# Two-plane moving operand for the weight-stationary projections, with the PSUM pools and their evacuation rearranged

A Trainium2 kernel in Tile, reviewed for correctness before it was run.

## The reference

~~~python
import math
import jax, jax.numpy as jnp
from jax import lax
import numpy as np
D_MODEL = 1024
BATCH = 1
SEQ = 256
DEPTH = 2
D_FF = 2816
D_POOL = 256
POOL_WINDOWS = (2, 4, 8, 16)
POOL_GROUP = D_POOL // len(POOL_WINDOWS)
D_CONV = 256
CONV_WIDTH = 3
NA_HEADS = 8
NA_HEAD_DIM = 64
D_NA = NA_HEADS * NA_HEAD_DIM
D_MIX = D_POOL + D_CONV + D_NA
GRID_W = 64
NA_ROWS = 8
NA_COLS = 16
D_IN = D_POOL + 3 * D_CONV + 3 * D_NA
ALPHA = (2.0 * DEPTH) ** 0.25
BETA = (8.0 * DEPTH) ** -0.25
LN_EPS = 1e-5
NEG_INF = -1e30
kernel_name = "hybrid_pool_conv_natten_encoder"
def layer_norm(x, g, b):
    xf = x.astype(jnp.float32)
    mu = jnp.mean(xf, axis=-1, keepdims=True)
    var = jnp.mean(jnp.square(xf - mu), axis=-1, keepdims=True)
    y = (xf - mu) * lax.rsqrt(var + LN_EPS)
    return (y * g.astype(jnp.float32) + b.astype(jnp.float32)).astype(x.dtype)
def swiglu(x, w_gate, w_up, w_down):
    return (jax.nn.silu(x @ w_gate) * (x @ w_up)) @ w_down
def pool_mixer(u, pool_w, pool_scale):
    bsz, s, _ = u.shape
    ng = len(POOL_WINDOWS)
    uf = u.astype(jnp.float32).reshape(bsz, s, ng, POOL_GROUP)
    cs = jnp.concatenate([jnp.zeros((bsz, 1, ng, POOL_GROUP), jnp.float32),
                          jnp.cumsum(uf, axis=1)], axis=1)
    t = jnp.arange(s)
    outs = []
    for g, w in enumerate(POOL_WINDOWS):
        lo = jnp.clip(t - w // 2, 0, s)
        hi = jnp.clip(t - w // 2 + w, 0, s)
        cnt = (hi - lo).astype(jnp.float32)[None, :, None]
        mean = (cs[:, hi, g] - cs[:, lo, g]) / cnt
        outs.append(mean - uf[:, :, g])
    p = jnp.stack(outs, axis=2).astype(u.dtype)
    y = jnp.einsum('bsgc,gcd->bsgd', p, pool_w) * pool_scale.reshape(ng, POOL_GROUP)
    return y.reshape(bsz, s, D_POOL)
def gated_conv_mixer(gate_b, gate_c, h, conv_w):
    z = gate_c * h
    zp = jnp.pad(z, ((0, 0), (1, 1), (0, 0)))
    y = conv_w[0] * zp[:, :-2] + conv_w[1] * zp[:, 1:-1] + conv_w[2] * zp[:, 2:]
    return gate_b * y
def neighbourhood_attention(q, k, v, rpb):
    bsz, s, _ = q.shape
    rows = s // GRID_W
    kr = min(NA_ROWS, rows)
    shp = (bsz, rows, GRID_W, NA_HEADS, NA_HEAD_DIM)
    q, k, v = q.reshape(shp), k.reshape(shp), v.reshape(shp)
    r = jnp.arange(rows)
    row_start = jnp.clip(r - kr // 2, 0, rows - kr)
    row_idx = row_start[:, None] + jnp.arange(kr)[None, :]
    kb = k[:, row_idx]
    vb = v[:, row_idx]
    c = jnp.arange(GRID_W)
    col_start = jnp.clip(c - NA_COLS // 2, 0, GRID_W - NA_COLS)
    col_valid = (c[None, :] >= col_start[:, None]) & (c[None, :] < col_start[:, None] + NA_COLS)
    dr = row_idx - r[:, None] + (NA_ROWS - 1)
    dc = jnp.clip(c[None, :] - c[:, None], -(NA_COLS - 1), NA_COLS - 1) + (NA_COLS - 1)
    bias = rpb[:, dr[:, None, :, None], dc[None, :, None, :]]
    scores = jnp.einsum('brqhd,brikhd->bhrqik', q, kb).astype(jnp.float32) * (NA_HEAD_DIM ** -0.5)
    scores = scores + bias.astype(jnp.float32)
    scores = jnp.where(col_valid[:, None, :], scores, NEG_INF)
    p = jax.nn.softmax(scores, axis=(-2, -1)).astype(v.dtype)
    o = jnp.einsum('bhrqik,brikhd->brqhd', p, vb)
    return o.reshape(bsz, s, D_NA)
def setup_inputs(seed: int = 0) -> dict:
    key = jax.random.key(seed)
    ks = jax.random.split(key, 16)
    L, D, F = DEPTH, D_MODEL, D_FF
    nrm = lambda k, shp: jax.random.normal(k, shp, jnp.float32)
    x = nrm(ks[0], (BATCH, SEQ, D))
    ffn1_w_gate = nrm(ks[1], (L, D, F)) * D ** -0.5
    ffn1_w_up = nrm(ks[2], (L, D, F)) * D ** -0.5
    ffn1_w_down = nrm(ks[3], (L, F, D)) * (BETA * F ** -0.5)
    ffn2_w_gate = nrm(ks[4], (L, D, F)) * D ** -0.5
    ffn2_w_up = nrm(ks[5], (L, D, F)) * D ** -0.5
    ffn2_w_down = nrm(ks[6], (L, F, D)) * (BETA * F ** -0.5)
    col_scale = jnp.concatenate([
        jnp.ones((D_POOL + 2 * D_CONV,), jnp.float32),
        jnp.full((D_CONV,), BETA, jnp.float32),
        jnp.ones((2 * D_NA,), jnp.float32),
        jnp.full((D_NA,), BETA, jnp.float32)])
    w_in = nrm(ks[7], (L, D, D_IN)) * D ** -0.5 * col_scale
    pool_w = nrm(ks[8], (L, len(POOL_WINDOWS), POOL_GROUP, POOL_GROUP)) * POOL_GROUP ** -0.5
    pool_scale = 1.0 + 0.1 * nrm(ks[9], (L, D_POOL))
    conv_w = nrm(ks[10], (L, CONV_WIDTH, D_CONV)) * CONV_WIDTH ** -0.5
    rpb = 0.02 * nrm(ks[11], (L, NA_HEADS, 2 * NA_ROWS - 1, 2 * NA_COLS - 1))
    w_out = nrm(ks[12], (L, D_MIX, D)) * (BETA * D_MIX ** -0.5)
    ln_g = 1.0 + 0.05 * nrm(ks[13], (L, 3, D))
    ln_b = 0.02 * nrm(ks[14], (L, 3, D))
    return {"x": x,
            "ffn1_w_gate": ffn1_w_gate, "ffn1_w_up": ffn1_w_up, "ffn1_w_down": ffn1_w_down,
            "ffn2_w_gate": ffn2_w_gate, "ffn2_w_up": ffn2_w_up, "ffn2_w_down": ffn2_w_down,
            "w_in": w_in, "pool_w": pool_w, "pool_scale": pool_scale, "conv_w": conv_w,
            "rpb": rpb, "w_out": w_out, "ln_g": ln_g, "ln_b": ln_b}
def reference(x, ffn1_w_gate, ffn1_w_up, ffn1_w_down, ffn2_w_gate, ffn2_w_up, ffn2_w_down,
              w_in, pool_w, pool_scale, conv_w, rpb, w_out, ln_g, ln_b):
    splits = np.cumsum([D_POOL, D_CONV, D_CONV, D_CONV, D_NA, D_NA])
    for l in range(DEPTH):
        x = layer_norm(ALPHA * x + 0.5 * swiglu(x, ffn1_w_gate[l], ffn1_w_up[l], ffn1_w_down[l]),
                       ln_g[l, 0], ln_b[l, 0])
        proj = x @ w_in[l]
        u, gb, gc, h, q, k, v = jnp.split(proj, splits, axis=-1)
        y_a = pool_mixer(u, pool_w[l], pool_scale[l])
        y_b = gated_conv_mixer(gb, gc, h, conv_w[l])
        y_c = neighbourhood_attention(q, k, v, rpb[l])
        y = jnp.concatenate([y_a, y_b, y_c], axis=-1) @ w_out[l]
        x = layer_norm(ALPHA * x + y, ln_g[l, 1], ln_b[l, 1])
        x = layer_norm(ALPHA * x + 0.5 * swiglu(x, ffn2_w_gate[l], ffn2_w_up[l], ffn2_w_down[l]),
                       ln_g[l, 2], ln_b[l, 2])
    return x
_drawn_inputs = setup_inputs
def setup_inputs(seed=0):
    import zlib
    import numpy as np
    out = dict(_drawn_inputs(seed))
    spreads = {}
    factors = {'pool_scale': 2.667, 'rpb': 64.0}
    for name, (base, spread) in spreads.items():
        noise = np.random.default_rng([zlib.crc32(name.encode()), seed]).standard_normal(out[name].shape)
        drawn = base * np.exp(spread * noise) if base else spread * noise
        out[name] = __import__('jax').numpy.asarray(drawn.astype(out[name].dtype))
    for name, factor in factors.items():
        out[name] = (out[name] * factor).astype(out[name].dtype)
    return out
~~~

## The kernel before

This version passed the check below.

~~~python
import math
from contextlib import ExitStack
import concourse.bass as bass
import concourse.tile as tile
from concourse import mybir
from concourse.masks import make_identity
from concourse._compat import with_exitstack
F32 = mybir.dt.float32
F32R = mybir.dt.float32r
AF = mybir.ActivationFunctionType
ALU = mybir.AluOpType
AX = mybir.AxisListType
PSUM = bass.MemoryType.PSUM
P = 128
SEQ = 256
NT = SEQ // P
D = 1024
KC = D // P
DFF = 2816
DEPTH = 2
HEADS = 8
HD = 64
GRID = 64
ROWS = SEQ // GRID
NA_COLS = 16
WINDOWS = (2, 4, 8, 16)
PADL = 8
ALPHA = (2.0 * DEPTH) ** 0.25
EPS = 1e-5
NEG = -1e30
QB = GRID // 2
KW = QB + NA_COLS // 2
KOFF = GRID - KW
WIN = KW + NA_COLS // 2
TABW = WIN + QB - 1
TAB0 = QB - NA_COLS // 2
W_SLOTS = 24
RAW_SLOTS = 4
PZ = 4
ORDER = (0, 1, 4, 5, 6, 7, 2, 3)
_BACC = {"dynamic_dma_scratch_size": 1024}
X1_AT = 4
X1_TR = 3
LN_TR = (4.5, 7.2)
GB_AT = 14.0
H_TR = 4.1
U_TR = 2.6
POOL_AT = 16.0
A_S = 1.5
A_STEP = 0.8
A_NORM = 2.6
A_TR = 1.2
A_PV = 1.4
MM512 = 0.218
MM256 = 0.1095
class Pacer:
    def __init__(self, units, load):
        self.clock = 0.0
        self.hooks = []
        self.count = 0
        self.plan = units
        self.load = load
        self.next = 0
        self.live = {}
        self.limit = W_SLOTS // 2
        self.stop = len(units)
    def at(self, delay, tag, fn):
        self.hooks.append((self.clock + delay, self.count, tag, fn))
        self.count += 1
    def run(self, due):
        while True:
            found = sorted((h for h in self.hooks if due(h)), key=lambda h: (h[0], h[1]))
            if not found:
                return
            self.hooks.remove(found[0])
            found[0][3]()
    def step(self, us):
        self.clock += us
        self.run(lambda h: h[0] <= self.clock)
        self.pump(1)
    def need(self, tag):
        self.run(lambda h: h[2] == tag)
    def emit(self):
        key, src, shape = self.plan[self.next]
        self.next += 1
        self.live[key] = self.load(src, shape)
    def pump(self, most):
        while most and self.next < self.stop and len(self.live) < self.limit:
            self.emit()
            most -= 1
    def get(self, key):
        while key not in self.live:
            assert len(self.live) < self.limit, (key, list(self.live))
            self.emit()
        return self.live[key]
    def free(self, key):
        del self.live[key]
@with_exitstack
def encoder_kernel(
    ctx: ExitStack,
    tc: tile.TileContext,
    x, f1g, f1u, f1d, f2g, f2u, f2d,
    w_in, pool_w, pool_scale, conv_w, rpb, w_out, ln_g, ln_b,
    out,
):
    nc = tc.nc
    PE, ACT, DVE, POOL, SP = nc.tensor, nc.scalar, nc.vector, nc.gpsimd, nc.sync
    cp = ctx.enter_context(tc.tile_pool(name="cp", bufs=1))
    rawp = ctx.enter_context(tc.tile_pool(name="rawp", bufs=RAW_SLOTS))
    wp = ctx.enter_context(tc.tile_pool(name="wp", bufs=W_SLOTS))
    hp = ctx.enter_context(tc.tile_pool(name="hp", bufs=6))
    xp = ctx.enter_context(tc.tile_pool(name="xp", bufs=1))
    tp = ctx.enter_context(tc.tile_pool(name="tp", bufs=5))
    ap_ = ctx.enter_context(tc.tile_pool(name="ap", bufs=6))
    bp = ctx.enter_context(tc.tile_pool(name="bp", bufs=1))
    sp = ctx.enter_context(tc.tile_pool(name="sp", bufs=4))
    ps_acc = ctx.enter_context(tc.tile_pool(name="ps_acc", bufs=4, space=PSUM))
    ps_mm = ctx.enter_context(tc.tile_pool(name="ps_mm", bufs=4, space=PSUM))
    ctx.enter_context(tc.manual_schedule(engines={PE.engine, ACT.engine, DVE.engine, POOL.engine, SP.engine}))
    counter = [0]
    def nm(s):
        counter[0] += 1
        return f"{s}_{counter[0]}"
    def f32(t):
        return t.bitcast(F32)
    def dram(ap, offset, dims):
        return bass.AP(tensor=ap.tensor, offset=ap.offset + offset, ap=dims)
    def mirrored(v):
        dims = [list(d) for d in v.ap]
        step, n = dims[-1]
        dims[-1] = [-step, n]
        return bass.AP(tensor=v.tensor, offset=v.offset + (n - 1) * step, ap=dims)
    def halves(n):
        return [slice(i * n // 2, (i + 1) * n // 2) for i in range(2)]
    def bank(tag="mm"):
        pool = ps_mm if tag == "mm" else ps_acc
        return pool.tile([P, 512], F32, tag=tag, name=nm(tag))
    def unit_tiles(shape):
        raw = rawp.tile([P, 1024], F32, tag="raw", name=nm("raw"))
        hi = wp.tile([P, 1024], F32R, tag="w", name=nm("whi"))
        lo = wp.tile([P, 1024], F32R, tag="w", name=nm("wlo"))
        return [t.rearrange("p (a b) -> p a b", a=shape[0]) for t in (raw, hi, lo)]
    def split(raw, hi, lo):
        ACT.copy(hi, raw)
        DVE.tensor_tensor(lo, raw, f32(hi), ALU.subtract)
    def load(src, shape):
        raw, hi, lo = unit_tiles(shape)
        SP.dma_start(raw, src)
        split(raw, hi, lo)
        return hi, lo
    def col_units(key, w, c0, cols):
        k = 1024 // cols
        return [
            (
                (*key, i),
                w[i * k * P : (i + 1) * k * P, c0 : c0 + cols].rearrange("(k p) c -> p k c", p=P),
                (k, cols),
            )
            for i in range(KC // k)
        ]
    def row_unit(key, w, f):
        return [((*key, f), w[f * P : (f + 1) * P, :].rearrange("p (a b) -> p a b", a=2), (2, 512))]
    NCH = DFF // P
    NPAIR = NCH // 2
    TAIL = 3
    def behind(p):
        return [q for q in ([0, 1] if p == 2 else [p - 1]) if q < NPAIR - TAIL]
    def ffn_plan(key, wg, wu, wd):
        units = col_units((*key, "g", 0), wg, 0, 512) + col_units((*key, "u", 0), wu, 0, 512)
        for p in range(2, NPAIR):
            units += col_units((*key, "g", p), wg, p * 256, 256)
            units += col_units((*key, "u", p), wu, p * 256, 256)
            for q in behind(p):
                units += row_unit((*key, "d"), wd, 2 * q) + row_unit((*key, "d"), wd, 2 * q + 1)
        for f in range(2 * (NPAIR - TAIL), NCH):
            units += row_unit((*key, "d"), wd, f)
        return units
    PROJ = {"q0": 1024, "k0": 1536, "q1": 1280, "k1": 1792, "gc": 512, "h": 768}
    def mixer_plan(key, wi, wo):
        units = col_units((*key, "v"), wi, 2048, 512) + col_units((*key, "ug"), wi, 0, 512)
        for name, c0 in PROJ.items():
            units += col_units((*key, name), wi, c0, 256)
        for c in ORDER:
            units += row_unit((*key, "o"), wo, c)
        return units
    units, starts = [], [0]
    for l in range(DEPTH):
        for part in (
            ffn_plan((l, 0), f1g[l], f1u[l], f1d[l]),
            mixer_plan((l, 1), w_in[l], w_out[l]),
            ffn_plan((l, 2), f2g[l], f2u[l], f2d[l]),
        ):
            units += part
            starts.append(len(units))
    pc = Pacer(units, load)
    xs = [xp.tile([P, D], F32, tag=f"x{t}", name=nm("x")) for t in range(NT)]
    def load_x(t, h):
        SP.dma_start(xs[t][:, halves(D)[h]], x[0, t * P : (t + 1) * P, halves(D)[h]])
    key0, src0, shape0 = units[0]
    first = unit_tiles(shape0)
    for h in range(2):
        load_x(0, h)
        SP.dma_start(first[0][:, h], src0[:, h])
    ident = cp.tile([P, P], F32, tag="ident", name="ident")
    make_identity(nc, ident)
    half_t = cp.tile([P, 1], F32, tag="half", name="half_t")
    POOL.memset(half_t, -0.5)
    def new_xT():
        hi = xp.tile([P, KC, SEQ], F32R, tag="xhi", name=nm("xhi"))
        lo = xp.tile([P, KC, SEQ], F32R, tag="xlo", name=nm("xlo"))
        return hi, lo
    def transpose_x(t, half, xT):
        ts = slice(t * P, (t + 1) * P)
        tr = bank().rearrange("p (a b) -> p a b", a=4)
        for j in range(4):
            kc = half * 4 + j
            PE.transpose(tr[:, j, :], xs[t][:, kc * P : (kc + 1) * P], ident)
        ks = slice(half * 4, half * 4 + 4)
        ACT.copy(xT[0][:, ks, ts], tr)
        DVE.tensor_tensor(xT[1][:, ks, ts], tr, f32(xT[0][:, ks, ts]), ALU.subtract)
    def x_stat(ps, key, cols, t, xT, free):
        k = 1024 // cols
        ts = slice(t * P, (t + 1) * P)
        for i in range(KC // k):
            x_stat_unit(ps, key, i, cols, ts, xT)
            if free:
                pc.free((*key, i))
            if i < KC // k - 1:
                pc.step(3 * k * MM512)
    def x_stat_unit(ps, key, i, cols, ts, xT):
        k = 1024 // cols
        hi, lo = pc.get((*key, i))
        for j in range(k):
            kc = i * k + j
            PE.matmul(ps, xT[0][:, kc, ts], hi[:, j, :], start=(kc == 0), stop=False)
            PE.matmul(ps, xT[1][:, kc, ts], hi[:, j, :], start=False, stop=False)
            PE.matmul(ps, xT[0][:, kc, ts], lo[:, j, :], start=False, stop=(kc == KC - 1))
    def w_stat(ps, key, xT):
        for ft in range(2):
            c = slice(ft * P, (ft + 1) * P)
            for i in range(2):
                hi, lo = pc.get((*key, i))
                for j in range(4):
                    kc = i * 4 + j
                    o = ps[:, ft * SEQ : (ft + 1) * SEQ]
                    PE.matmul(o, hi[:, j, c], xT[0][:, kc, :], start=(kc == 0), stop=False)
                    PE.matmul(o, hi[:, j, c], xT[1][:, kc, :], start=False, stop=False)
                    PE.matmul(o, lo[:, j, c], xT[0][:, kc, :], start=False, stop=(kc == KC - 1))
                if ft == 1:
                    pc.free((*key, i))
                if ft == 0 or i == 0:
                    pc.step(12 * MM256)
    def r_stat(ps, key, act, t, n, first, last):
        hi, lo = pc.get(key)
        ts = slice(t * P, (t + 1) * P)
        PE.matmul(ps, act[0][:, ts], hi[:, n, :], start=first, stop=False)
        PE.matmul(ps, act[1][:, ts], hi[:, n, :], start=False, stop=False)
        PE.matmul(ps, act[0][:, ts], lo[:, n, :], start=False, stop=last)
    gbs = []
    def load_gb(l, i):
        g = xp.tile([P, D], F32, tag="lng", name=nm("lng"))
        b = xp.tile([P, D], F32, tag="lnb", name=nm("lnb"))
        SP.dma_start(g, dram(ln_g, (l * 3 + i) * D, [[0, P], [1, D]]))
        SP.dma_start(b, dram(ln_b, (l * 3 + i) * D, [[0, P], [1, D]]))
        gbs.append((g, b))
    hs = halves(D)
    def ln_stats(t, n, acc, stats):
        xt = xs[t][:, hs[n]]
        DVE.scalar_tensor_tensor(xt, xt, ALPHA, acc, ALU.mult, ALU.add)
        DVE.bn_stats(stats[:, n, :], xt)
    def ln_rest(t, stats, store):
        g, b = gbs[-1]
        xt = xs[t]
        mv = sp.tile([P, 2], F32, tag="mv", name=nm("mv"))
        rs = sp.tile([P, 1], F32, tag="rs", name=nm("rs"))
        DVE.bn_aggr(mv, stats.rearrange("p a b -> p (a b)"))
        POOL.tensor_scalar(rs, mv[:, 1:2], EPS, None, ALU.add)
        POOL.tensor_tensor(rs, rs, half_t, ALU.pow)
        for h in range(2):
            DVE.scalar_tensor_tensor(xt[:, hs[h]], xt[:, hs[h]], mv[:, 0:1], g[:, hs[h]], ALU.subtract, ALU.mult)
        for c in hs:
            DVE.scalar_tensor_tensor(xt[:, c], xt[:, c], rs[:, 0:1], b[:, c], ALU.mult, ALU.add)
            if store:
                SP.dma_start(out[0, t * P : (t + 1) * P, c], xt[:, c])
    def finish(keys, act, acc, last_key, next_gb, store, stop):
        nT = None if store else new_xT()
        for t in range(NT):
            stats = sp.tile([P, 2, 6], F32, tag="stats", name=nm("stats"))
            by_half = t == 0 or store
            if not by_half:
                pc.stop = stop
            for c in keys[:2] if by_half else keys:
                for n in range(2):
                    r_stat(acc[t][n], c, act(c), t, n, False, c == last_key)
                    if t == 1 and n == 1:
                        pc.free(c)
                    pc.step(3 * MM512)
            for n in range(2):
                for c in keys[2:] if by_half else ():
                    r_stat(acc[t][n], c, act(c), t, n, False, c == last_key)
                    if t == 1 and n == 1:
                        pc.free(c)
                    if n == 0 or c != last_key:
                        pc.step(3 * MM512)
                    else:
                        pc.clock += 3 * MM512
                ln_stats(t, n, acc[t][n], stats)
            ln_rest(t, stats, store)
            pc.stop = len(units)
            if not store:
                for h in range(2):
                    pc.at(LN_TR[t] + 0.6 * h, f"x{t}", lambda t=t, h=h: transpose_x(t, h, nT))
        if next_gb:
            pc.at(GB_AT, "gb", lambda: load_gb(*next_gb))
        return nT
    def new_h():
        return hp.tile([P, 2, 2, SEQ], F32R, tag="h", name=nm("hT"))
    def silu(gate):
        sg = tp.tile([P, 512], F32, tag="t", name=nm("sg"))
        ACT.activation(sg, gate, AF.Silu)
        return sg
    def gated(up, sg):
        hf = tp.tile([P, 512], F32, tag="t", name=nm("hf"))
        DVE.scalar_tensor_tensor(hf, up, 0.5, sg, ALU.mult, ALU.mult)
        return hf
    def ffn(key, xT, next_gb, stop, store=False):
        hts = {0: new_h(), 1: new_h()}
        def gated_transposed(t, gate, up):
            hf = gated(up, gate[0])
            def tr_():
                tr = bank().rearrange("p (a b) -> p a b", a=4)
                for j in range(4):
                    PE.transpose(tr[:, j, :], hf[:, j * P : (j + 1) * P], ident)
                ts = slice(t * P, (t + 1) * P)
                for q in range(2):
                    src = tr[:, 2 * q : 2 * q + 2, :]
                    ACT.copy(hts[q][:, 0, :, ts], src)
                    DVE.tensor_tensor(hts[q][:, 1, :, ts], src, f32(hts[q][:, 0, :, ts]), ALU.subtract)
            pc.at(H_TR, "h", tr_)
        gk, uk = (*key, "g", 0), (*key, "u", 0)
        if key == (0, 0):
            for h in range(2):
                transpose_x(0, h, xT)
                split(*[f[:, h] for f in first])
            pc.live[key0] = first[1:]
            pc.next = 1
            pc.pump(X1_AT - 1)
            for h in range(2):
                load_x(1, h)
            res = []
            for k in (gk, uk):
                ps = [bank() for _ in range(NT)]
                seq = [(i, t) for i in range(4) for t in range(NT)]
                if k is gk:
                    seq = [(i, 0) for i in range(X1_AT)] + [(i, 1) for i in range(X1_AT)] + seq[2 * X1_AT :]
                for at, (i, t) in enumerate(seq):
                    if k is gk and at == X1_TR:
                        for h in range(2):
                            transpose_x(1, h, xT)
                    x_stat_unit(ps[t], k, i, 512, slice(t * P, (t + 1) * P), xT)
                    if t == 1:
                        pc.free((*k, i))
                    if not (k is gk and t == 0 and i < X1_AT):
                        pc.step(6 * MM512)
                res.append([silu(p) for p in ps] if k is gk else ps)
            for t in range(NT):
                gated_transposed(t, (res[0][t],), res[1][t])
            pc.step(0)
        else:
            for t in range(NT):
                pc.need(f"x{t}")
                gate = bank()
                x_stat(gate, gk, 512, t, xT, t == 1)
                sg = silu(gate)
                pc.step(6 * MM512)
                up = bank()
                x_stat(up, uk, 512, t, xT, t == 1)
                gated_transposed(t, (sg,), up)
                pc.step(6 * MM512)
        acc = [[None, None], [None, None]]
        def act(k):
            f = k[-1]
            return [hts[f // 2][:, i, f % 2, :] for i in range(2)]
        for p in range(2, NPAIR):
            gate = bank()
            w_stat(gate, (*key, "g", p), xT)
            sg = silu(gate)
            pc.step(12 * MM256)
            up = bank()
            w_stat(up, (*key, "u", p), xT)
            hT = hts[p] = new_h()
            hf = gated(up, sg).rearrange("p (a b) -> p a b", a=2)
            ACT.copy(hT[:, 0], hf)
            DVE.tensor_tensor(hT[:, 1], hf, f32(hT[:, 0]), ALU.subtract)
            pc.step(12 * MM256)
            pc.need("h")
            for q in behind(p):
                for f in (2 * q, 2 * q + 1):
                    k = (*key, "d", f)
                    for t in range(NT):
                        for n in range(2):
                            if acc[t][n] is None:
                                acc[t][n] = bank("acc")
                            r_stat(acc[t][n], k, act(k), t, n, f == 0, False)
                        if t == 1:
                            pc.free(k)
                        pc.step(6 * MM512)
        keys = [(*key, "d", f) for f in range(2 * (NPAIR - TAIL), NCH)]
        return finish(keys, act, acc, keys[-1], next_gb, store, stop)
    consts = {}
    def setup():
        icnt = cp.tile([P, 2, SEQ], F32, tag="icnt", name="icnt")
        for g, w in enumerate(WINDOWS):
            ps_, j = (g % 2) * 64, g // 2
            region = icnt[ps_ : ps_ + 64, j, :]
            POOL.memset(region, 1.0 / w)
            for t in list(range(w // 2)) + list(range(SEQ - w // 2 + 1, SEQ)):
                cnt = min(t - w // 2 + w, SEQ) - max(t - w // 2, 0)
                POOL.memset(icnt[ps_ : ps_ + 64, j, t : t + 1], 1.0 / cnt)
        mask = cp.tile([P, 2, KW], F32, tag="mask", name="mask")
        POOL.memset(mask, 0.0)
        half = NA_COLS // 2
        for r in range(ROWS):
            for b in range(2):
                m = mask[r * QB : (r + 1) * QB, b, :]
                off = b * KOFF - b * QB - (QB - 1)
                low = m if b == 0 else m[:, 0 : GRID - NA_COLS - KOFF]
                n = low.shape[-1]
                POOL.affine_select(
                    out=low, in_=low, pattern=[[1, n]], compare_op=ALU.is_ge, fill=NEG,
                    base=off + half, channel_multiplier=1,
                )
                k0 = NA_COLS if b == 0 else 0
                high = m[:, k0:KW]
                POOL.affine_select(
                    out=high, in_=high, pattern=[[-1, KW - k0]], compare_op=ALU.is_ge, fill=NEG,
                    base=half - 1 - off - k0, channel_multiplier=-1,
                )
        pw = cp.tile([P, DEPTH, 2, P], F32, tag="pw", name="pw")
        POOL.memset(pw, 0.0)
        rows = cp.tile([16, P], F32, tag="rows", name="rows")
        for l in range(DEPTH):
            for e in range(2):
                for j in range(2):
                    SP.dma_start(
                        pw[e * 64 : (e + 1) * 64, l, j, e * 64 : (e + 1) * 64], pool_w[l, 2 * j + e, :, :]
                    )
        SP.dma_start(rows[0:12, :], conv_w.rearrange("l w (t p) -> (l w t) p", p=P))
        SP.dma_start(rows[12:16, :], pool_scale.rearrange("l (t p) -> (l t) p", p=P))
        cw = cp.tile([P, 16], F32, tag="cw", name="cw")
        def columns():
            trp = bank()[:, 0:16]
            PE.transpose(trp, rows, ident[0:16, 0:16])
            DVE.tensor_copy(cw, trp)
        pc.at(30, "cw", columns)
        tab = ap_.tile([P, 7 * TABW], F32, tag="a", name="tab")
        tabv = tab[0:16, :].rearrange("p (a b) -> p a b", a=7)
        POOL.memset(tab[0:16, :], 0.0)
        SP.dma_start(
            tabv[:, :, TAB0 : TAB0 + 2 * NA_COLS - 1],
            rpb.rearrange("l h r c -> (l h) r c")[:, 4:11, :],
        )
        tabs = []
        for r in range(ROWS):
            dt_ = tc.dram_tile([DEPTH * HEADS, ROWS, TABW], F32, name=f"tab{r}")
            pc.at(20 + 2 * r, "tab", lambda r=r, dt_=dt_: SP.dma_start(dt_, tabv[:, ROWS - 1 - r : 2 * ROWS - 1 - r, :]))
            tabs.append(dt_)
        pz = []
        for i in range(PZ):
            z = cp.tile([P, 2, ROWS, GRID], F32, tag=f"pz{i}", name=f"pz{i}")
            POOL.memset(z, 0.0)
            pz.append(z)
        consts.update(pz=pz, npz=0)
        consts.update(icnt=icnt, mask=mask, pw=pw, cw=cw, tabs=tabs)
    def load_bias(l, q):
        n = 4 * ROWS
        rv = bp.tile([P, n, WIN], F32, tag="rbias", name=nm("rbias"))
        for r in range(ROWS):
            SP.dma_start(
                rv[r * QB : (r + 1) * QB, :, :],
                dram(consts["tabs"][r], (l * HEADS + 4 * q) * ROWS * TABW, [[1, QB], [TABW, n], [1, WIN]]),
            )
        bias = bp.tile([P, 2, n, KW], F32, tag="bias", name=nm("bias"))
        for b in range(2):
            sh = (WIN - KW) * (1 - b)
            POOL.tensor_tensor(
                bias[:, b], rv[:, :, sh : sh + KW],
                consts["mask"][:, b : b + 1, :].to_broadcast([P, n, KW]), ALU.add,
            )
        return bias
    def mixers(l, xT, next_gb, stop):
        key = (l, 1)
        icnt, pw, cw = consts["icnt"], consts["pw"], consts["cw"]
        ys = [None] * 4
        def new_y(i):
            ys[i] = hp.tile([P, 2, 2, SEQ], F32R, tag="h", name=nm("yT"))
        v = hp.tile([P, NT, 512], F32, tag="h", name=nm("v"))
        U = ap_.tile([P, 2, SEQ + 2 * PADL], F32, tag="a", name=nm("U"))
        GB = ap_.tile([P, 2, SEQ], F32, tag="a", name=nm("GB"))
        POOL.memset(U[:, :, 0:PADL], 0.0)
        POOL.memset(U[:, :, PADL + SEQ :], 0.0)
        biases = {0: load_bias(l, 0)}
        def pool_means():
            S2 = ap_.tile([P, 2, 272], F32, tag="a", name=nm("S2"))
            POOL.tensor_tensor(S2[:, :, 1:272], U[:, :, 0:271], U[:, :, 1:272], ALU.add)
            S4 = ap_.tile([P, 2, 272], F32, tag="a", name=nm("S4"))
            POOL.tensor_tensor(S4[:, :, 2:271], S2[:, :, 1:270], S2[:, :, 3:272], ALU.add)
            S8 = ap_.tile([P, 2, 272], F32, tag="a", name=nm("S8"))
            POOL.tensor_tensor(S8[:, 0, 4:269], S4[:, 1, 2:267], S4[:, 1, 6:271], ALU.add)
            POOL.tensor_tensor(S8[64:, 1, 8:265], S8[64:, 0, 4:261], S8[64:, 0, 12:269], ALU.add)
            wn = slice(PADL, PADL + SEQ)
            pT = ap_.tile([P, 2, SEQ], F32, tag="a", name=nm("pT"))
            POOL.tensor_tensor(pT[0:64, 0, :], S2[0:64, 0, wn], icnt[0:64, 0, :], ALU.mult)
            POOL.tensor_tensor(pT[64:, 0, :], S4[64:, 0, wn], icnt[64:, 0, :], ALU.mult)
            POOL.tensor_tensor(pT[0:64, 1, :], S8[0:64, 0, wn], icnt[0:64, 1, :], ALU.mult)
            POOL.tensor_tensor(pT[64:, 1, :], S8[64:, 1, wn], icnt[64:, 1, :], ALU.mult)
            POOL.tensor_tensor(pT, pT, U[:, :, wn], ALU.subtract)
            def product():
                ps = bank().rearrange("p (a b) -> p a b", a=2)
                for j in range(2):
                    PE.matmul(ps[:, j, :], pw[:, l, j, :], pT[:, j, :], start=True, stop=True)
                ya = ap_.tile([P, 2, SEQ], F32, tag="a", name=nm("ya"))
                for j in range(2):
                    c = 12 + l * 2 + j
                    ACT.activation(ya[:, j, :], ps[:, j, :], AF.Copy, scale=cw[:, c : c + 1])
                new_y(0)
                ACT.copy(ys[0][:, 0], ya)
                DVE.tensor_tensor(ys[0][:, 1], ya, f32(ys[0][:, 0]), ALU.subtract)
            pc.at(POOL_AT, "ya", product)
        for t in range(NT):
            pc.need(f"x{t}")
            pv = bank()
            x_stat(pv, (*key, "v"), 512, t, xT, t == 1)
            ACT.copy(v[:, t, :], pv)
            pc.step(6 * MM512)
            pu = bank()
            x_stat(pu, (*key, "ug"), 512, t, xT, t == 1)
            un = tp.tile([P, 512], F32, tag="t", name=nm("un"))
            ACT.copy(un, pu)
            def spread(t=t, un=un):
                tr = bank().rearrange("p (a b) -> p a b", a=4)
                for j in range(4):
                    PE.transpose(tr[:, j, :], un[:, j * P : (j + 1) * P], ident)
                ACT.copy(U[:, :, PADL + t * P : PADL + (t + 1) * P], tr[:, 0:2, :])
                DVE.tensor_copy(GB[:, :, t * P : (t + 1) * P], tr[:, 2:4, :])
                if t == 1:
                    pool_means()
            pc.at(U_TR, "u", spread)
            pc.step(6 * MM512)
        def proj(name):
            ps = bank()
            w_stat(ps, (*key, name), xT)
            return ps.rearrange("p (a b) -> p a b", a=2)
        def conv_mixer(z):
            s = ap_.tile([P, 2, SEQ], F32, tag="a", name=nm("cs"))
            for j in range(2):
                tap = [cw[:, (l * 3 + k) * 2 + j : (l * 3 + k) * 2 + j + 1] for k in range(3)]
                DVE.tensor_scalar(s[:, j, :], z[:, j, 0:SEQ], tap[0], None, ALU.mult)
                for k in (1, 2):
                    DVE.scalar_tensor_tensor(s[:, j, :], z[:, j, k : k + SEQ], tap[k], s[:, j, :], ALU.mult, ALU.add)
            DVE.tensor_tensor(s, s, GB, ALU.mult)
            new_y(1)
            ACT.copy(ys[1][:, 0], s)
            DVE.tensor_tensor(ys[1][:, 1], s, f32(ys[1][:, 0]), ALU.subtract)
        def attention(j, qT, kT, q):
            st = {}
            new = [consts["pz"][(consts["npz"] + e) % PZ] for e in range(2)]
            consts["npz"] += 2
            tag = f"a{q}"
            def inner(z, b):
                return z[:, b, :, b * KOFF : b * KOFF + KW]
            def scores():
                S = [bank("acc")[:, 0 : 2 * ROWS * KW].rearrange("p (b n) -> p b n", b=2) for _ in range(2)]
                kv = kT.rearrange("p j (r c) -> p j r c", c=GRID)
                for b in range(2):
                    for e in range(2):
                        pr = slice(e * 64, e * 64 + 64)
                        PE.matmul(
                            S[e][:, b, :], qT[pr, j, b, :], kv[pr, j, :, b * KOFF : b * KOFF + KW],
                            start=True, stop=True,
                        )
                st["sm"] = []
                for e in range(2):
                    hh = 2 * j + e
                    Sb = tp.tile([P, 2, ROWS * KW], F32, tag="t", name=nm("Sb"))
                    bv = biases[q][:, :, hh * ROWS : (hh + 1) * ROWS, :].rearrange("p b i k -> p b (i k)")
                    DVE.tensor_tensor(Sb, S[e], bv, ALU.add)
                    mx = sp.tile([P, 2], F32, tag="mx", name=nm("mx"))
                    DVE.tensor_reduce(mx, Sb, AX.X, ALU.max, negate=True)
                    sm = sp.tile([P, 2], F32, tag="sm", name=nm("sm"))
                    for b in range(2):
                        ACT.activation(
                            inner(new[e], b), Sb[:, b, :].rearrange("p (i k) -> p i k", k=KW),
                            AF.Exp, bias=mx[:, b : b + 1], accum_out=sm[:, b : b + 1],
                        )
                    st["sm"].append(sm)
                pc.at(A_NORM, tag, normalise)
            def normalise():
                for e in range(2):
                    sm = st["sm"][e]
                    DVE.reciprocal(sm, sm)
                    for b in range(2):
                        DVE.tensor_scalar(inner(new[e], b), inner(new[e], b), sm[:, b : b + 1], None, ALU.mult)
                pc.at(A_TR, tag, transposed)
            def transposed():
                st["PT"] = []
                for e in range(2):
                    tr = bank().rearrange("p (a b) -> p a b", a=2)
                    for kc in range(2):
                        for b in range(2):
                            PE.transpose(
                                tr[:, kc, b * P : (b + 1) * P],
                                new[e][:, b, 2 * kc : 2 * kc + 2, :].rearrange("p r c -> p (r c)"), ident,
                            )
                    t_ = tp.tile([P, 2, SEQ], F32, tag="t", name=nm("PT"))
                    ACT.copy(t_, tr)
                    st["PT"].append(t_)
                pc.at(A_PV, tag, weighted)
            def weighted():
                po = bank()[:, 0:SEQ].rearrange("p (b r c) -> p b r c", b=2, r=ROWS)
                for kc in range(2):
                    for e in range(2):
                        c0 = (4 * q + 2 * j + e) * HD
                        PE.matmul(
                            po[e * 64 : e * 64 + 64], v[:, kc, c0 : c0 + HD], st["PT"][e][:, kc, :],
                            start=(kc == 0), stop=(kc == 1),
                        )
                if ys[2 + q] is None:
                    new_y(2 + q)
                y = ys[2 + q]
                for b in range(2):
                    src = mirrored(po[:, b])
                    dst = [
                        y[:, i, j, :].rearrange("p (r c) -> p r c", c=GRID)[:, :, b * QB : (b + 1) * QB]
                        for i in range(2)
                    ]
                    ACT.copy(dst[0], src)
                    DVE.tensor_tensor(dst[1], src, f32(dst[0]), ALU.subtract)
            return scores
        def qk(q):
            pq = proj(f"q{q}")
            qT = hp.tile([P, 2, 2, P], F32, tag="qk", bufs=4, name=nm("qT"))
            for j in range(2):
                for b in range(2):
                    src = mirrored(pq[:, j, :].rearrange("p (r c) -> p r c", c=GRID)[:, :, b * QB : (b + 1) * QB])
                    ACT.mul(qT[:, j, b, :].rearrange("p (r c) -> p r c", c=QB), src, HD ** -0.5)
            pc.step(12 * MM256)
            pk = proj(f"k{q}")
            kT = hp.tile([P, 2, SEQ], F32, tag="qk", bufs=4, name=nm("kT"))
            ACT.copy(kT, pk)
            first = attention(0, qT, kT, q)
            second = attention(1, qT, kT, q)
            pc.at(A_S, f"a{q}", first)
            pc.at(A_S + A_STEP, f"a{q}", second)
            pc.step(12 * MM256)
        qk(0)
        pc.at(A_S + A_STEP + 2, "bias1", lambda: biases.update({1: load_bias(l, 1)}))
        qk(1)
        p_ = proj("gc")
        gc = ap_.tile([P, 2, SEQ], F32, tag="a", name=nm("gc"))
        ACT.copy(gc, p_)
        pc.step(12 * MM256)
        p_ = proj("h")
        z = ap_.tile([P, 2, SEQ + 2], F32, tag="a", name=nm("z"))
        POOL.memset(z[:, :, 0:1], 0.0)
        POOL.memset(z[:, :, SEQ + 1 :], 0.0)
        DVE.tensor_tensor(z[:, :, 1 : SEQ + 1], p_, gc, ALU.mult)
        conv_mixer(z)
        pc.step(12 * MM256)
        acc = [[None, None], [None, None]]
        def act(k):
            c = k[-1]
            return [ys[c // 2][:, i, c % 2, :] for i in range(2)]
        keys = [(*key, "o", c) for c in ORDER]
        pc.need("ya")
        pc.need("a0")
        for k in keys[:2]:
            for t in range(NT):
                for n in range(2):
                    if acc[t][n] is None:
                        acc[t][n] = bank("acc")
                    r_stat(acc[t][n], k, act(k), t, n, k == keys[0], False)
                if t == 1:
                    pc.free(k)
                pc.step(6 * MM512)
        pc.need("a1")
        return finish(keys[2:], act, acc, keys[-1], next_gb, False, stop)
    pc.at(20, "gb", lambda: load_gb(0, 0))
    pc.at(24, "setup", setup)
    xT = new_xT()
    order = [(l, i) for l in range(DEPTH) for i in range(3)] + [None]
    for i, (l, part) in enumerate(order[:-1]):
        nxt = order[i + 1]
        if part == 1:
            xT = mixers(l, xT, nxt, starts[i + 1] + 8)
        else:
            xT = ffn((l, part), xT, nxt, starts[i + 1] + 8, store=nxt is None)
_INS = [
    "x", "ffn1_w_gate", "ffn1_w_up", "ffn1_w_down", "ffn2_w_gate", "ffn2_w_up", "ffn2_w_down",
    "w_in", "pool_w", "pool_scale", "conv_w", "rpb", "w_out", "ln_g", "ln_b",
]
_OUTS = [((1, SEQ, D), "float32")]
def kernel(**inputs):
    import numpy as _np
    import concourse.bacc as _bacc
    import concourse.tile as _tile
    from concourse import mybir as _mybir
    from concourse.bass_utils import run_bass_kernel_spmd as _run
    nc = _bacc.Bacc("TRN2", target_bir_lowering=False, num_devices=1, **_BACC)
    arrays, args = {}, []
    for name in _INS:
        a = _np.ascontiguousarray(inputs[name])
        arrays[f"in_{name}_dram"] = a
        args.append(nc.dram_tensor(f"in_{name}_dram", a.shape, _mybir.dt.from_np(a.dtype), kind="ExternalInput").ap())
    for i, (shape, dtype) in enumerate(_OUTS):
        dt = _mybir.dt.from_np(_np.dtype(dtype))
        args.append(nc.dram_tensor(f"out_{i}_dram", shape, dt, kind="ExternalOutput").ap())
    with _tile.TileContext(nc) as tc:
        encoder_kernel(tc, *args)
    r = _run(nc, [arrays], core_ids=[0])
    got = tuple(r.results[0][f"out_{i}_dram"] for i in range(len(_OUTS)))
    return got[0]
~~~

## The change

The projections that hold weights stationary now stream the high and low planes of the transposed activations as one 512-column moving operand, so the high weights serve both planes in a single matmul. A second 256-column matmul adds the low-weight product onto the high-plane half. Each projection therefore takes a two-bank PSUM tile from `ps_two`, and `lower` plus one vector operation sum the two halves on the way to SBUF. All one-bank work moves into a four-slot pool `ps_one`, and the scratch pool `tp` gains one buffer.

~~~diff
--- before.py
+++ after.py
@@ -51,9 +51,9 @@
 A_NORM = 2.6
 A_TR = 1.2
 A_PV = 1.4
 MM512 = 0.218
-MM256 = 0.1095
+MM768 = 0.347
 class Pacer:
     def __init__(self, units, load):
         self.clock = 0.0
         self.hooks = []
@@ -109,14 +109,14 @@
     rawp = ctx.enter_context(tc.tile_pool(name="rawp", bufs=RAW_SLOTS))
     wp = ctx.enter_context(tc.tile_pool(name="wp", bufs=W_SLOTS))
     hp = ctx.enter_context(tc.tile_pool(name="hp", bufs=6))
     xp = ctx.enter_context(tc.tile_pool(name="xp", bufs=1))
-    tp = ctx.enter_context(tc.tile_pool(name="tp", bufs=5))
+    tp = ctx.enter_context(tc.tile_pool(name="tp", bufs=6))
     ap_ = ctx.enter_context(tc.tile_pool(name="ap", bufs=6))
     bp = ctx.enter_context(tc.tile_pool(name="bp", bufs=1))
     sp = ctx.enter_context(tc.tile_pool(name="sp", bufs=4))
-    ps_acc = ctx.enter_context(tc.tile_pool(name="ps_acc", bufs=4, space=PSUM))
-    ps_mm = ctx.enter_context(tc.tile_pool(name="ps_mm", bufs=4, space=PSUM))
+    ps_one = ctx.enter_context(tc.tile_pool(name="ps_one", bufs=4, space=PSUM))
+    ps_two = ctx.enter_context(tc.tile_pool(name="ps_two", bufs=2, space=PSUM))
     ctx.enter_context(tc.manual_schedule(engines={PE.engine, ACT.engine, DVE.engine, POOL.engine, SP.engine}))
     counter = [0]
     def nm(s):
         counter[0] += 1
@@ -131,11 +131,12 @@
         dims[-1] = [-step, n]
         return bass.AP(tensor=v.tensor, offset=v.offset + (n - 1) * step, ap=dims)
     def halves(n):
         return [slice(i * n // 2, (i + 1) * n // 2) for i in range(2)]
-    def bank(tag="mm"):
-        pool = ps_mm if tag == "mm" else ps_acc
-        return pool.tile([P, 512], F32, tag=tag, name=nm(tag))
+    def bank(tag="acc"):
+        return ps_one.tile([P, 512], F32, tag="acc", name=nm(tag))
+    def banks():
+        return ps_two.tile([P, 2, 2, SEQ], F32, tag="mm", name=nm("mm"))
     def unit_tiles(shape):
         raw = rawp.tile([P, 1024], F32, tag="raw", name=nm("raw"))
         hi = wp.tile([P, 1024], F32R, tag="w", name=nm("whi"))
         lo = wp.tile([P, 1024], F32R, tag="w", name=nm("wlo"))
@@ -205,11 +206,10 @@
     make_identity(nc, ident)
     half_t = cp.tile([P, 1], F32, tag="half", name="half_t")
     POOL.memset(half_t, -0.5)
     def new_xT():
-        hi = xp.tile([P, KC, SEQ], F32R, tag="xhi", name=nm("xhi"))
-        lo = xp.tile([P, KC, SEQ], F32R, tag="xlo", name=nm("xlo"))
-        return hi, lo
+        both = xp.tile([P, 2, KC, SEQ], F32R, tag="xT", name=nm("xT"))
+        return both[:, 0], both[:, 1], both
     def transpose_x(t, half, xT):
         ts = slice(t * P, (t + 1) * P)
         tr = bank().rearrange("p (a b) -> p a b", a=4)
         for j in range(4):
@@ -241,16 +241,24 @@
             for i in range(2):
                 hi, lo = pc.get((*key, i))
                 for j in range(4):
                     kc = i * 4 + j
-                    o = ps[:, ft * SEQ : (ft + 1) * SEQ]
-                    PE.matmul(o, hi[:, j, c], xT[0][:, kc, :], start=(kc == 0), stop=False)
-                    PE.matmul(o, hi[:, j, c], xT[1][:, kc, :], start=False, stop=False)
-                    PE.matmul(o, lo[:, j, c], xT[0][:, kc, :], start=False, stop=(kc == KC - 1))
+                    PE.matmul(
+                        ps[:, ft], hi[:, j, c], xT[2][:, :, kc, :],
+                        start=(kc == 0), stop=False, skip_group_check=True,
+                    )
+                    PE.matmul(
+                        ps[:, ft, 0], lo[:, j, c], xT[0][:, kc, :],
+                        start=False, stop=(kc == KC - 1), skip_group_check=True,
+                    )
                 if ft == 1:
                     pc.free((*key, i))
                 if ft == 0 or i == 0:
-                    pc.step(12 * MM256)
+                    pc.step(4 * MM768)
+    def lower(ps, scale=1.0):
+        t = tp.tile([P, 2, SEQ], F32, tag="t", name=nm("lw"))
+        ACT.activation(t, ps[:, :, 1], AF.Copy, scale=scale)
+        return t
     def r_stat(ps, key, act, t, n, first, last):
         hi, lo = pc.get(key)
         ts = slice(t * P, (t + 1) * P)
         PE.matmul(ps, act[0][:, ts], hi[:, n, :], start=first, stop=False)
@@ -381,19 +389,23 @@
         def act(k):
             f = k[-1]
             return [hts[f // 2][:, i, f % 2, :] for i in range(2)]
         for p in range(2, NPAIR):
-            gate = bank()
+            gate = banks()
             w_stat(gate, (*key, "g", p), xT)
-            sg = silu(gate)
-            pc.step(12 * MM256)
-            up = bank()
+            sg = lower(gate)
+            DVE.tensor_tensor(sg, gate[:, :, 0], sg, ALU.add)
+            ACT.activation(sg, sg, AF.Silu)
+            pc.step(4 * MM768)
+            up = banks()
             w_stat(up, (*key, "u", p), xT)
             hT = hts[p] = new_h()
-            hf = gated(up, sg).rearrange("p (a b) -> p a b", a=2)
+            hf = lower(up, 0.5)
+            DVE.scalar_tensor_tensor(hf, up[:, :, 0], 0.5, hf, ALU.mult, ALU.add)
+            DVE.tensor_tensor(hf, hf, sg, ALU.mult)
             ACT.copy(hT[:, 0], hf)
             DVE.tensor_tensor(hT[:, 1], hf, f32(hT[:, 0]), ALU.subtract)
-            pc.step(12 * MM256)
+            pc.step(4 * MM768)
             pc.need("h")
             for q in behind(p):
                 for f in (2 * q, 2 * q + 1):
                     k = (*key, "d", f)
@@ -547,11 +559,11 @@
                     pool_means()
             pc.at(U_TR, "u", spread)
             pc.step(6 * MM512)
         def proj(name):
-            ps = bank()
+            ps = banks()
             w_stat(ps, (*key, name), xT)
-            return ps.rearrange("p (a b) -> p a b", a=2)
+            return ps
         def conv_mixer(z):
             s = ap_.tile([P, 2, SEQ], F32, tag="a", name=nm("cs"))
             for j in range(2):
                 tap = [cw[:, (l * 3 + k) * 2 + j : (l * 3 + k) * 2 + j + 1] for k in range(3)]
@@ -638,36 +650,42 @@
                     DVE.tensor_tensor(dst[1], src, f32(dst[0]), ALU.subtract)
             return scores
         def qk(q):
             pq = proj(f"q{q}")
+            ql = lower(pq, HD ** -0.5)
             qT = hp.tile([P, 2, 2, P], F32, tag="qk", bufs=4, name=nm("qT"))
+            DVE.scalar_tensor_tensor(ql, pq[:, :, 0], HD ** -0.5, ql, ALU.mult, ALU.add)
             for j in range(2):
                 for b in range(2):
-                    src = mirrored(pq[:, j, :].rearrange("p (r c) -> p r c", c=GRID)[:, :, b * QB : (b + 1) * QB])
-                    ACT.mul(qT[:, j, b, :].rearrange("p (r c) -> p r c", c=QB), src, HD ** -0.5)
-            pc.step(12 * MM256)
+                    src = mirrored(ql[:, j, :].rearrange("p (r c) -> p r c", c=GRID)[:, :, b * QB : (b + 1) * QB])
+                    ACT.copy(qT[:, j, b, :].rearrange("p (r c) -> p r c", c=QB), src)
+            pc.step(4 * MM768)
             pk = proj(f"k{q}")
             kT = hp.tile([P, 2, SEQ], F32, tag="qk", bufs=4, name=nm("kT"))
-            ACT.copy(kT, pk)
+            kl = lower(pk)
+            DVE.tensor_tensor(kT, pk[:, :, 0], kl, ALU.add)
             first = attention(0, qT, kT, q)
             second = attention(1, qT, kT, q)
             pc.at(A_S, f"a{q}", first)
             pc.at(A_S + A_STEP, f"a{q}", second)
-            pc.step(12 * MM256)
+            pc.step(4 * MM768)
         qk(0)
         pc.at(A_S + A_STEP + 2, "bias1", lambda: biases.update({1: load_bias(l, 1)}))
         qk(1)
         p_ = proj("gc")
         gc = ap_.tile([P, 2, SEQ], F32, tag="a", name=nm("gc"))
-        ACT.copy(gc, p_)
-        pc.step(12 * MM256)
+        gl = lower(p_)
+        DVE.tensor_tensor(gc, p_[:, :, 0], gl, ALU.add)
+        pc.step(4 * MM768)
         p_ = proj("h")
+        hl = lower(p_)
         z = ap_.tile([P, 2, SEQ + 2], F32, tag="a", name=nm("z"))
         POOL.memset(z[:, :, 0:1], 0.0)
         POOL.memset(z[:, :, SEQ + 1 :], 0.0)
-        DVE.tensor_tensor(z[:, :, 1 : SEQ + 1], p_, gc, ALU.mult)
+        DVE.tensor_tensor(hl, p_[:, :, 0], hl, ALU.add)
+        DVE.tensor_tensor(z[:, :, 1 : SEQ + 1], hl, gc, ALU.mult)
         conv_mixer(z)
-        pc.step(12 * MM256)
+        pc.step(4 * MM768)
         acc = [[None, None], [None, None]]
         def act(k):
             c = k[-1]
             return [ys[c // 2][:, i, c % 2, :] for i in range(2)]
~~~

## The check

The check is the build for the chip, then a run in the instruction-level simulator with its race detector on. The run must end, and the outputs must be finite and agree with the reference within bounds. The ways it can end:

A. it passes
B. a data race: two accesses to the same memory (SBUF, PSUM or DRAM) that nothing orders, a PSUM bank conflict among them
C. a semaphore race: a wait that different increments can meet, or an increment or clear that is not ordered with a wait and can change what the wait sees
D. deadlock or hang: instructions wait on each other for ever, whether the build finds the cycle, the simulator stops, or the run times out
E. NaN or inf turns up in an output or on the way
F. wrong values: finite, but they differ from the reference by more than the check allows
G. a read of memory that was never written or still holds another tile's data, or an access out of bounds
H. the build refuses the kernel: no space, an operand or instruction that the hardware rules do not allow, or a check of the builder such as low-precision accumulation
I. the chip stops the program with an error

## The review, before the run

**Matmul arithmetic: safe.** `ps[:, ft]` is 2 x 256 fp32, exactly one 2 KiB bank. `xT[2][:, :, kc, :]` supplies 512 columns, which is the moving limit. At kc = 0 the 512-column matmul with `start` clears and writes the whole bank. The `lo` matmul then accumulates on half 0. Half 1 ends as hi·xlo and half 0 as hi·xhi + lo·xhi, the same three products as before. Half 1 never sees `stop`, but the Trainium skill's PSUM page says `last_mm` has no observable effect, and `skip_group_check=True` covers the group check.

**Evacuation: safe.** `lower` copies half 1 on ACT, and the DVE add of half 0 reads that copy, so the two engines are ordered. Each DVE operation has one PSUM input. The scales are right: 0.5 on both halves of `up`, and `HD ** -0.5` on both halves of q. `xT[0]` and `xT[1]` are views of the same tile as `xT[2]`, so dependencies are tracked.

**PSUM size: fits.** `ps_one` is 4 x 1 bank and `ps_two` is 2 x 2 banks, eight in total.

**Scratch slots: safe in code order.** `ql`, `kl`, `gl` and `hl` are consumed at once. `Sb` lives inside `scores`, and `PT` lives until `weighted`. Six slots suffice.

**SBUF: very tight.** Padded to 32 bytes, the pools are:
- cp 13728, rawp 16384, wp 98304
- hp 32768, xp 32768, tp 12288
- ap 13440, bp 8192, sp 768

The sum is 228640 bytes per partition. 224 KiB less a 1024-byte scratch leaves 228352. If padding is charged to every buffer, the sixth `tp` buffer overshoots by about 288 bytes. Without padding it fits. This is a real risk of refusal.

**One-bank slots: the least trusted place.** Formerly `bank()` drew on `ps_mm` and only `bank("acc")` on `ps_acc`. Now every call returns `ps_one.tile(..., tag="acc")`, so the argument only affects the name. In an FFN the four `acc[t][n]` tiles are first written in the `behind(2)` loop and stay live until `ln_stats` in `finish`. Any other `bank()` in that span needs a fifth slot.

The callers checked are:
- FFN `tr_` hooks: `pc.need("h")` drains them before `acc` is taken. Safe.
- `transpose_x` for t = 0: fires after `ln_stats` has read `acc[0][*]`, so two slots are free. Safe.
- Mixer `product` and the q = 0 attention: drained by `pc.need("ya")` and `pc.need("a0")`. Safe.
- The q = 1 attention chain: lasts about 9.7 µs with step rounding and ends during the `gc` and `h` projections, before `acc` is taken. Safe.
- `columns()` in `setup`: `trp = bank()[:, 0:16]`, scheduled by `pc.at(30, "cw", columns)`. Nothing calls `need("cw")`.

The clock in the first FFN runs as follows:
- The x-stationary part takes 12 steps of 1.308, reaching 15.7.
- p = 2 adds eight steps of 1.388, reaching 26.8. `setup` fires inside it at 24.02, so `columns` is due at 54.02.
- The four `acc` tiles are allocated from 26.8 on, and the eight down-projection steps reach 37.3.
- p = 3 ends at 53.6.
- The first step of p = 4 reaches 54.99, and `columns` runs inside the gate's `w_stat`.

All four `ps_one` slots then hold partial sums that still need matmuls up to the last `finish` key. `PE.transpose(trp, rows, ...)` must wait for one of them to be released. PE is in `manual_schedule`, so those matmuls come after the transpose on the same engine. The release needs instructions behind the waiter, which is a cycle. The build should find it. No later shift of a few microseconds helps, because `acc` is held for most of the FFN.

A 2%, B 1%, C 1%, D 55%, E 1%, F 2%, G 2%, H 35%, I 1%

Forecast: D

## The result

The version was refused by the build.

~~~text
ValueError: Not enough space for pool "sp" with 0.75 kb per partition, max_allocated=0 in MemoryType.SB. There was 0.3125 kb per partition left
  Pool allocated at kernel.py:116
  line 737, in kernel: encoder_kernel(tc, *args)
~~~

## The repair

A later version passed the same check. Against the failing version:

~~~diff
--- before.py
+++ after.py
@@ -110,7 +110,7 @@
     wp = ctx.enter_context(tc.tile_pool(name="wp", bufs=W_SLOTS))
     hp = ctx.enter_context(tc.tile_pool(name="hp", bufs=6))
     xp = ctx.enter_context(tc.tile_pool(name="xp", bufs=1))
-    tp = ctx.enter_context(tc.tile_pool(name="tp", bufs=6))
+    tp = ctx.enter_context(tc.tile_pool(name="tp", bufs=5))
     ap_ = ctx.enter_context(tc.tile_pool(name="ap", bufs=6))
     bp = ctx.enter_context(tc.tile_pool(name="bp", bufs=1))
     sp = ctx.enter_context(tc.tile_pool(name="sp", bufs=4))
@@ -136,6 +136,8 @@
         return ps_one.tile([P, 512], F32, tag="acc", name=nm(tag))
     def banks():
         return ps_two.tile([P, 2, 2, SEQ], F32, tag="mm", name=nm("mm"))
+    def apart(two):
+        return two.rearrange("p a b c -> p a (b c)")
     def unit_tiles(shape):
         raw = rawp.tile([P, 1024], F32, tag="raw", name=nm("raw"))
         hi = wp.tile([P, 1024], F32R, tag="w", name=nm("whi"))
@@ -356,8 +358,9 @@
             for h in range(2):
                 load_x(1, h)
             res = []
-            for k in (gk, uk):
-                ps = [bank() for _ in range(NT)]
+            both = [apart(banks()) for _ in range(NT)]
+            for which, k in enumerate((gk, uk)):
+                ps = [b[:, which] for b in both]
                 seq = [(i, t) for i in range(4) for t in range(NT)]
                 if k is gk:
                     seq = [(i, 0) for i in range(X1_AT)] + [(i, 1) for i in range(X1_AT)] + seq[2 * X1_AT :]
@@ -377,11 +380,11 @@
         else:
             for t in range(NT):
                 pc.need(f"x{t}")
-                gate = bank()
+                both = apart(banks())
+                gate, up = both[:, 0], both[:, 1]
                 x_stat(gate, gk, 512, t, xT, t == 1)
                 sg = silu(gate)
                 pc.step(6 * MM512)
-                up = bank()
                 x_stat(up, uk, 512, t, xT, t == 1)
                 gated_transposed(t, (sg,), up)
                 pc.step(6 * MM512)
@@ -464,7 +467,7 @@
             trp = bank()[:, 0:16]
             PE.transpose(trp, rows, ident[0:16, 0:16])
             DVE.tensor_copy(cw, trp)
-        pc.at(30, "cw", columns)
+        consts["columns"] = columns
         tab = ap_.tile([P, 7 * TABW], F32, tag="a", name="tab")
         tabv = tab[0:16, :].rearrange("p (a b) -> p a b", a=7)
         POOL.memset(tab[0:16, :], 0.0)
@@ -512,6 +515,8 @@
         POOL.memset(U[:, :, 0:PADL], 0.0)
         POOL.memset(U[:, :, PADL + SEQ :], 0.0)
         biases = {0: load_bias(l, 0)}
+        if l == 0:
+            pc.at(POOL_AT - 4, "cw", consts["columns"])
         def pool_means():
             S2 = ap_.tile([P, 2, 272], F32, tag="a", name=nm("S2"))
             POOL.tensor_tensor(S2[:, :, 1:272], U[:, :, 0:271], U[:, :, 1:272], ALU.add)
@@ -541,11 +546,11 @@
             pc.at(POOL_AT, "ya", product)
         for t in range(NT):
             pc.need(f"x{t}")
-            pv = bank()
+            both = apart(banks())
+            pv, pu = both[:, 0], both[:, 1]
             x_stat(pv, (*key, "v"), 512, t, xT, t == 1)
             ACT.copy(v[:, t, :], pv)
             pc.step(6 * MM512)
-            pu = bank()
             x_stat(pu, (*key, "ug"), 512, t, xT, t == 1)
             un = tp.tile([P, 512], F32, tag="t", name=nm("un"))
             ACT.copy(un, pu)
@@ -690,8 +695,8 @@
             c = k[-1]
             return [ys[c // 2][:, i, c % 2, :] for i in range(2)]
         keys = [(*key, "o", c) for c in ORDER]
-        pc.need("ya")
-        pc.need("a0")
+        for tag in ("ya", "a0", "a1"):
+            pc.need(tag)
         for k in keys[:2]:
             for t in range(NT):
                 for n in range(2):
@@ -701,7 +706,6 @@
                 if t == 1:
                     pc.free(k)
                 pc.step(6 * MM512)
-        pc.need("a1")
         return finish(keys[2:], act, acc, keys[-1], next_gb, False, stop)
     pc.at(20, "gb", lambda: load_gb(0, 0))
     pc.at(24, "setup", setup)
~~~

## Which parts matter

Each of these was run through the same check:

- the repair without its part at lines 380 to 384 (from `gate = bank()`) of the failing version: passed the check
- the repair without its part at lines 544 to 548 (from `pv = bank()`) of the failing version: passed the check
- the repair without its part at lines 693 to 704 (from `pc.need("ya")`) of the failing version: passed the check
- only the part of the repair at lines 113 to 113 (from `tp = ctx.enter_context(tc.tile_pool(name="tp", bufs=6))`) of the failing version: deadlocked ("DeadlockException: Deadlock detected! / Tile acc_139_826 (needed by I-827, InstMatmult from kernel.py::465) is waiting for a slot of tag 'acc' of pool 'ps_one' (bufs=4); all of that tag's slots are held by acc_100_604, acc_101_608, acc_102_612, acc_99_600. / Tile whi_141_846 (needed by I-849, InstTensorCopy from kernel.py::145) is waiting for a slot of tag 'w' of pool 'wp' (bufs=24); all of that tag's slots are held by whi_104_617, whi_107_635, whi_110_653, whi_113_671, whi_117_702, whi_121_720, whi_125_753, whi_130_775, whi_133_794, whi_136_812, whi_92_")
- the repair without its part at lines 467 to 515 (from `pc.at(30, "cw", columns)`) of the failing version: deadlocked ("DeadlockException: Deadlock detected! / Tile whi_139_844 (needed by I-847, InstTensorCopy from kernel.py::147) is waiting for a slot of tag 'w' of pool 'wp' (bufs=24); all of that tag's slots are held by whi_102_615, whi_105_633, whi_108_651, whi_111_669, whi_115_700, whi_119_718, whi_123_751, whi_128_773, whi_131_792, whi_134_810, whi_90_572, whi_95_593, wlo_103_616, wlo_106_634, wlo_109_652, wlo_112_670, wlo_116_701, wlo_120_719, wlo_124_752, wlo_129_774, wlo_132_793, wlo_135_811, wlo_91_573, wlo_96_594. / Tile acc_137_824 (needed by I-825, InstMatmult")
- only the part of the repair at lines 139 to 360 (from `def unit_tiles(shape):`) of the failing version: was refused by the build, as before

## Why

**The fault.** The SBUF pools no longer fit in a partition. The line that causes it is `tp = ctx.enter_context(tc.tile_pool(name="tp", bufs=6))`, which had `bufs=5` in the passing version. The largest tiles of tag "t" are 512 fp32 values, so one more buffer costs 2048 bytes per partition.

The rest of the SBUF demand did not grow. The merged `xT` tile is 2 x 8 x 256 x 4 = 16384 bytes, which equals the old `xhi` and `xlo` together.

**The arithmetic of the message.** Pool "sp" has five tags. Padded to 32 bytes, `stats` takes 64 bytes, and `mv`, `rs`, `mx` and `sm` take 32 each. That is 192 bytes, and four buffers make 768, the 0.75 kb of the message. Unpadded it would be 304 bytes, so the message shows that padding is charged.

The pools opened before it come to:
- cp 13728, rawp 16384, wp 98304
- hp 32768, xp 32768, tp 12288
- ap 13440, bp 8192

The sum is 227872 bytes. The message reports 0.3125 kb left, or 320 bytes, so "sp" is 448 bytes short. The tool names line 116 because "sp", the last SBUF pool opened, is the one that no longer fits; the pool that grew is at line 113.

With five buffers in `tp`, 320 + 2048 - 768 = 1600 bytes remain.

**What the repair cures.** Setting `bufs=5` removes the refusal by giving back real space. Five slots were enough, since the repair passes with them. The part at lines 139 to 360 alone leaves `bufs=6` and was refused as before.

**A second fault behind the first.** With only line 113 repaired, the build deadlocks. The waiter is the tile of the matmult at line 465, which is `PE.transpose(trp, rows, ident[0:16, 0:16])` in `columns`.

Every `bank()` now draws on the four slots of `ps_one`. The holders are acc_99 to acc_102, four names taken in a row and earlier in code order than the waiter acc_139. This fits the four `acc[t][n]` sums of the first FFN. Those sums are released only after the last `r_stat` matmuls and `ln_stats` in `finish`, which are issued after the transpose. PE is in `manual_schedule`, so the transpose waits for a slot whose release depends on matmuls queued behind it. The wait on the full `wp` pool fits the same cycle: the weights' readers on PE are held up.

The cure is `consts["columns"] = columns` together with `pc.at(POOL_AT - 4, "cw", consts["columns"])`. It moves the transpose into the first mixer, before its `acc` sums are taken. The repair without this part deadlocks, so it is needed. It cures the cycle, since the tile is no longer asked for while four sums hold the pool.

**What is not needed, taken singly.** Three parts can each be left out by itself and the check still passes:
- the paired gate and up banks at lines 380 to 384
- the paired `pv` and `pu` banks at lines 544 to 548
- the earlier `pc.need("a1")` at lines 693 to 704

**Not settled.** The repair without the part at lines 139 to 360 was not run, nor was line 113 together with the `columns` move and nothing else. The count and the message imply a budget of 228192 bytes. That is 160 less than 224 KiB minus the 1024-byte scratch, and nothing shown says what takes them.

## On a chip

The build refuses the kernel, so nothing reaches a chip. The Trainium skill's SBUF page gives trn2 224 KiB per partition, or 229376 bytes, and the padded pools plus the 1024-byte scratch come to 229664, so the tiles cannot be placed as the allocator lays them out. By the same count the unpadded tiles would fit, so the shortage needs both the sixth `tp` buffer and the padding.

## The review in hindsight

The review found the cause of the refusal but gave it 35% and chose D. The step that went wrong is "If padding is charged to every buffer, the sixth `tp` buffer overshoots by about 288 bytes. Without padding it fits." The padding was left as an open condition, although SBUF slots are padded to 32 bytes and the review's own table already used padded sizes. With that closed, its sum of 228640 against 228352 was a refusal. The real shortfall was 448 bytes, because the usable budget was 160 bytes lower than assumed.

It also did not ask which failure comes first. The run shows the space refusal reported while the deadlock was still in the code.

Its deadlock analysis was right as a second fault. With only line 113 repaired, the build names the transpose in `columns` waiting on four held slots of `ps_one`. Its judgement that the q = 1 attention chain was safe agrees with the run that left out the earlier `pc.need("a1")`.

## What to carry to other kernels

When a change adds a buffer to a pool, add up every SBUF pool at padded size, with each tag at its largest tile times its buffers, and compare the sum with what the partition leaves after the reserved scratch before studying the schedule. Treat a margin of a few hundred bytes as a risk, since 160 bytes here went to something the count did not show. The pool named in the error may only be the last one opened, so look for the pool that grew. When two PSUM tags are merged into one, list every caller of the shared allocator, timed hooks included, and check that none can fire while long-lived accumulators hold all the slots. A build refusal can hide a second fault, as it did here.
